# A change to a kernel

A Trainium2 kernel in Tile. Each change is traced through the code before it is run; then its result is given, and at the end why.

## The inputs

From the reference program:

~~~python
D_MODEL = 1024
BATCH = 1
SEQ = 1024
DEPTH = 1
MIX_WIDTH = D_MODEL
GLA_HEADS = 4
GLA_DV = MIX_WIDTH // 2 // GLA_HEADS
GLA_DK = GLA_DV // 2
GLA_GATE_RANK = 16
GLA_GATE_NORM = 16.0
GLA_CHUNK = 64
SWA_HEAD_DIM = 64
SWA_Q_HEADS = MIX_WIDTH // 2 // SWA_HEAD_DIM
SWA_KV_HEADS = 2
SWA_BLOCK = 128
SWA_WINDOW = 128
REL_BUCKETS = 32
REL_MAX_DIST = 128
D_FF = 4 * D_MODEL
NORM_EPS = 1e-6
COL_SIZES = (
    GLA_HEADS * GLA_DK,
    GLA_HEADS * GLA_DK,
    GLA_HEADS * GLA_DV,
    GLA_HEADS * GLA_DV,
    2 * GLA_GATE_RANK,
    SWA_Q_HEADS * SWA_HEAD_DIM,
    SWA_KV_HEADS * SWA_HEAD_DIM,
    SWA_KV_HEADS * SWA_HEAD_DIM,
)
IN_COLS = int(sum(COL_SIZES))
SPLITS = [int(s) for s in np.cumsum(COL_SIZES)[:-1]]
kernel_name = "hybrid_gla_swa_bidir_encoder_layer"
_drawn_inputs = setup_inputs
def setup_inputs(seed: int = 0) -> dict:
    key = jax.random.key(seed)
    ks = jax.random.split(key, 20)
    nrm = lambda k, shape, scale: jax.random.normal(k, shape, jnp.float32) * scale
    gain = lambda k, shape: 1.0 + nrm(k, shape, 0.02)
    gla_w = GLA_HEADS * GLA_DK
    return {
        "x": nrm(ks[0], (BATCH, SEQ, D_MODEL), 1.0),
        "norm_mix_pre": gain(ks[1], (DEPTH, D_MODEL)),
        "w_in": nrm(ks[2], (DEPTH, D_MODEL, IN_COLS), D_MODEL ** -0.5),
        "w_gate_up_fwd": nrm(ks[3], (DEPTH, GLA_GATE_RANK, gla_w), GLA_GATE_RANK ** -0.5),
        "b_gate_fwd": nrm(ks[4], (DEPTH, gla_w), 0.1),
        "w_gate_up_bwd": nrm(ks[5], (DEPTH, GLA_GATE_RANK, gla_w), GLA_GATE_RANK ** -0.5),
        "b_gate_bwd": nrm(ks[6], (DEPTH, gla_w), 0.1),
        "gla_norm": gain(ks[7], (DEPTH, GLA_DV)),
        "swa_sink": nrm(ks[8], (DEPTH, SWA_Q_HEADS), 0.5),
        "rel_bias": nrm(ks[9], (REL_BUCKETS, SWA_Q_HEADS), 0.5),
        "w_out": nrm(ks[10], (DEPTH, MIX_WIDTH, D_MODEL), MIX_WIDTH ** -0.5),
        "norm_mix_post": gain(ks[11], (DEPTH, D_MODEL)),
        "norm_mlp_pre": gain(ks[12], (DEPTH, D_MODEL)),
        "w_up": nrm(ks[13], (DEPTH, D_MODEL, D_FF), D_MODEL ** -0.5),
        "w_down": nrm(ks[14], (DEPTH, D_FF, D_MODEL), D_FF ** -0.5),
        "norm_mlp_post": gain(ks[15], (DEPTH, D_MODEL)),
    }
def setup_inputs(seed=0):
    import zlib
    import numpy as np
    out = dict(_drawn_inputs(seed))
    spreads = {}
    factors = {'gla_norm': 3.692,
     'swa_sink': 64.0,
     'norm_mix_post': 3.788,
     'norm_mlp_pre': 13.79,
     'norm_mlp_post': 17.699}
    for name, (base, spread) in spreads.items():
        noise = np.random.default_rng([zlib.crc32(name.encode()), seed]).standard_normal(out[name].shape)
        drawn = base * np.exp(spread * noise) if base else spread * noise
        out[name] = __import__('jax').numpy.asarray(drawn.astype(out[name].dtype))
    for name, factor in factors.items():
        out[name] = (out[name] * factor).astype(out[name].dtype)
    return out
~~~

## The kernel

This version passes the check below.

~~~python
import math
from contextlib import ExitStack
import numpy as np
import concourse.bass as bass
from concourse import mybir
F32 = mybir.dt.float32
F32R = mybir.dt.float32r
I32 = mybir.dt.int32
AF = mybir.ActivationFunctionType
ALU = mybir.AluOpType
D = 1024
S = 1024
NT = 8
FF = 4096
EPS = 1e-6
BIG = 1e30
C_Q, C_K, C_V, C_GA, C_Z, C_QS, C_KS, C_VS = 0, 256, 512, 1024, 1536, 1568, 2080, 2208
KB = 256
class Stop(Exception):
    pass
def hybrid_layer(tc, x, g_mix_pre, w_in, w_gu_f, b_g_f, w_gu_b, b_g_b, gla_norm, sink, rel_bias, w_out,
                 g_mix_post, g_mlp_pre, w_up, w_down, g_mlp_post, onehot, relmask, out):
    nc = tc.nc
    with ExitStack() as ctx:
        sb = ctx.enter_context(tc.tile_pool(name="sb", bufs=1))
        ps = ctx.enter_context(tc.tile_pool(name="ps", bufs=1, space=bass.MemoryType.PSUM))
        dr = ctx.enter_context(tc.tile_pool(name="dr", bufs=1, space=bass.MemoryType.DRAM))
        BUFS = {"mm": 2, "ga": 2, "tr": 2, "lg": 2}
        def bank(tag, name="bk"):
            return ps.tile([128, 512], F32, tag=tag, bufs=BUFS[tag], name=name)
        def slot(tag, kb, dt, name, bufs=1):
            t = sb.tile([128, int(kb * KB)], dt, tag=tag, bufs=bufs, name=name)
            def cut(off, n, *shape):
                ap = t[:, int(round(off * KB)):int(round(off * KB)) + n]
                if len(shape) == 2:
                    ap = ap.rearrange("p (a b) -> p a b", a=shape[0])
                return ap
            def cut3(off, a, b):
                return cut(off, a * b, a, b)
            cut.three = cut3
            return cut
        cst = slot("cst", 3.25, F32, "cst")
        ident = cst(0, 128)
        wdiag = cst(0.5, 128)
        mask_t = sb.tile([128, 128], I32, name="mask_lt")
        mask_lt = mask_t[:, :]
        so = [1.0]
        def small(n):
            ap = cst(so[0], n)
            so[0] += n / KB
            assert so[0] <= 3.25
            return ap
        gnh = small(1)
        sgn = small(2)
        mhalf = small(8)
        nsink = small(8)
        dsc = small(32).rearrange("p (h n) -> p h n", h=4)
        rings = {}
        def tiny_ring(name, n, w):
            rings[name] = [[small(w) for _ in range(n)], 0]
        tiny_ring("misc", 16, 8)
        tiny_ring("gla", 8, 4)
        tiny_ring("swa", 16, 4)
        def tiny(n=8, ring="misc"):
            r = rings[ring]
            r[1] += 1
            return r[0][r[1] % len(r[0])][:, 0:n]
        nc.scalar.preload_act_table_set("natural_log_exp_and_others")
        nc.gpsimd.memset(ident, 1.0)
        nc.gpsimd.affine_select(out=ident, in_=ident, pattern=[[1, 128]], base=0, channel_multiplier=-1,
                                compare_op=ALU.is_equal, fill=0.0)
        nc.vector.memset(mhalf, -0.5)
        nc.vector.memset(sgn[0:64, 0:1], 1.0 / 16)
        nc.vector.memset(sgn[64:128, 0:1], -1.0 / 16)
        nc.vector.memset(sgn[0:64, 1:2], -1.0 / 16)
        nc.vector.memset(sgn[64:128, 1:2], 1.0 / 16)
        def transpose4(dst_bank, srcs):
            for i, s in enumerate(srcs):
                nc.tensor.transpose(dst_bank[:, i * 128:(i + 1) * 128], s, ident)
        def rstd_of(ss, n=1):
            r = tiny(n)
            nc.gpsimd.tensor_scalar(r, ss, EPS, None, op0=ALU.add)
            nc.gpsimd.tensor_tensor(out=r, in0=r, in1=mhalf[:, 0:n], op=ALU.pow)
            return r
        def raw_tile():
            return slot("raw", 4, F32, "raw", 2)
        w_in_r = w_in[0].rearrange("(kt p) c -> p kt c", p=128)
        def split(raw, hi, lo):
            nc.scalar.copy(hi, raw)
            nc.vector.tensor_sub(lo, raw, hi)
        class Win:
            def fetch(self, cols):
                raw = raw_tile().three(0, 8, 128)
                w = 0
                for c0, n in cols:
                    nc.sync.dma_start(raw[:, :, w:w + n], w_in_r[:, :, c0:c0 + n])
                    w += n
                hi = slot("wh", 4, F32R, "wh", 2).three(0, 8, 128)
                lo = slot("wl", 4, F32R, "wl", 2).three(0, 8, 128)
                split(raw, hi, lo)
                return hi, lo
        uth = [None, None]
        utl = [None, None]
        for hf in range(2):
            uth[hf] = slot(f"U{2 * hf}", 16, F32R, "uth").three(0, 8, 512)
            utl[hf] = slot(f"U{2 * hf + 1}", 16, F32R, "utl").three(0, 8, 512)
        def dense_half(w, half):
            hi, lo = w
            p = bank("mm", "pin")
            n = 0
            for a, b in ((hi, uth[half]), (lo, uth[half]), (hi, utl[half])):
                for kt in range(8):
                    nc.tensor.matmul(p, lhsT=a[:, kt, :], rhs=b[:, kt, :], start=n == 0, stop=n == 23)
                    n += 1
            return p
        e0 = slot("G0", 16, F32, "e0")
        e1 = slot("G1", 16, F32, "e1")
        e2 = slot("G2", 20, F32, "e2")
        e3 = slot("G3", 8, F32R, "e3")
        e4 = slot("S3", 2, F32R, "e4")
        e5 = slot("S0", 16, F32, "e5")
        s2 = slot("S2", 18, F32, "s2")
        win = Win()
        seq = [("ks", [(C_KS, 128)]), ("vs", [(C_VS, 128)])]
        seq += [(f"qs{i}", [(C_QS + 64 * i, 64), (C_QS + 64 * (i + 4), 64)]) for i in range(4)]
        for hp in range(2):
            seq += [(f"k{hp}", [(C_K + 128 * hp, 128)]), (f"q{hp}", [(C_Q + 128 * hp, 128)])]
            seq += [(f"v{h}", [(C_V + 128 * h, 128)]) for h in (2 * hp, 2 * hp + 1)]
        seq += [(f"ga{h}", [(C_GA + 128 * h, 128)]) for h in range(4)]
        queue = []
        nxt = [0]
        def fetch_next():
            if nxt[0] < len(seq):
                queue.append((seq[nxt[0]][0], win.fetch(seq[nxt[0]][1])))
                nxt[0] += 1
        def dense(name):
            nm, w = queue.pop(0)
            assert nm == name, (nm, name)
            r = [dense_half(w, 0), dense_half(w, 1)]
            fetch_next()
            return r
        gb = e0(12, 1024)
        xts = [e0(4 * t, 1024) for t in range(3)] + [e5(4 * t, 1024) for t in range(4)]
        xt = []
        def load_x(t):
            xt.append(xts[t % 7])
            nc.sync.dma_start(xt[t], x[0, t * 128:(t + 1) * 128, :])
        load_x(0)
        nc.sync.dma_start(gb, g_mix_pre.broadcast_to([128, 1024]))
        load_x(1)
        zraw = raw_tile().three(0, 8, 32)
        nc.sync.dma_start(zraw, w_in_r[:, :, C_Z:C_Z + 32])
        zw = e4.three(0, 8, 64)
        nc.scalar.copy(zw[:, :, 0:32], zraw)
        nc.vector.tensor_sub(zw[:, :, 32:64], zraw, zw[:, :, 0:32])
        load_x(2)
        load_x(3)
        for t in range(NT):
            xn = e1(4 * (t % 2), 1024)
            ss = tiny(1)
            nc.scalar.activation(xn, xt[t], AF.Square, scale=1.0 / 32, accum_out=ss)
            r = rstd_of(ss)
            nc.vector.scalar_tensor_tensor(out=xn, in0=xt[t], scalar=r, in1=gb, op0=ALU.mult, op1=ALU.mult)
            for k4 in range(2):
                p = bank("tr", "pxt")
                transpose4(p, [xn[:, (k4 * 4 + j) * 128:(k4 * 4 + j + 1) * 128] for j in range(4)])
                p3 = p.rearrange("p (a b) -> p a b", a=4)
                h_ = uth[t // 4][:, k4 * 4:k4 * 4 + 4, (t % 4) * 128:(t % 4 + 1) * 128]
                l_ = utl[t // 4][:, k4 * 4:k4 * 4 + 4, (t % 4) * 128:(t % 4 + 1) * 128]
                nc.scalar.copy(h_, p3)
                nc.vector.tensor_sub(l_, p3, h_)
            if t == 0:
                for k in range(4, 7):
                    load_x(k)
                fetch_next()
                load_x(7)
            if t == 2:
                fetch_next()
        nc.gpsimd.memset(wdiag, 1.0)
        nc.gpsimd.affine_select(out=wdiag, in_=wdiag, pattern=[[1, 128]], base=0, channel_multiplier=-1,
                                compare_op=ALU.not_equal, fill=2.0)
        nc.gpsimd.memset(mask_lt, 1)
        nc.gpsimd.affine_select(out=mask_lt, in_=mask_lt, pattern=[[1, 128]], base=0, channel_multiplier=-1,
                                compare_op=ALU.is_gt, fill=0)
        nc.gpsimd.memset(dsc, 0.0)
        nc.sync.dma_start(gnh, gla_norm.rearrange("a p -> p a"))
        sk = tiny(8)
        nc.sync.dma_start(sk, sink.broadcast_to([128, 8]))
        nc.vector.tensor_scalar(nsink, sk, -1.0, None, op0=ALU.mult)
        bias = s2.three(0, 8, 384)
        oh = s2(12, 512)[0:32]
        rb = s2(14, 8)[0:32]
        rm = e2(16, 512)[0:8]
        brow = s2(15, 512)[0:8]
        nc.sync.dma_start(oh, onehot)
        nc.sync.dma_start(rb, rel_bias)
        nc.sync.dma_start(rm, relmask.broadcast_to([8, 512]))
        pb = bank("lg", "pb")
        nc.tensor.matmul(pb[0:8, :], lhsT=rb, rhs=oh, start=True, stop=True)
        nc.vector.scalar_tensor_tensor(out=brow, in0=pb[0:8, :], scalar=-1.0, in1=rm, op0=ALU.mult, op1=ALU.add)
        bscr = dr.tile([8, 128 * 512], F32, name="bscr")
        nc.sync.dma_start(bscr.rearrange("h (c j) -> h c j", c=128), brow[:, None, :].broadcast_to([8, 128, 512]))
        for h in range(8):
            src = bscr[h, 127:127 + 511 * 128].rearrange("(c j) -> c j", j=511)[:, 0:384]
            nc.sync.dma_start(bias[:, h, :], src)
        graw = e2.three(14, 4, 128)
        gw = e3.three(4, 4, 128)
        glo = e3.three(6, 4, 128)
        nc.gpsimd.memset(graw[0:96], 0.0)
        for r0 in (0, 32, 64):
            nc.sync.dma_start(graw[r0:r0 + 16, :, 0:64], w_gu_f[0].rearrange("p (h d) -> p h d", h=4))
            nc.sync.dma_start(graw[r0 + 16:r0 + 32, :, 64:128], w_gu_b[0].rearrange("p (h d) -> p h d", h=4))
        nc.sync.dma_start(graw[96:97, :, 0:64], b_g_f.rearrange("a (h d) -> a h d", h=4))
        nc.sync.dma_start(graw[96:97, :, 64:128], b_g_b.rearrange("a (h d) -> a h d", h=4))
        nc.scalar.copy(gw[0:97], graw[0:97])
        nc.vector.tensor_sub(glo[64:97], graw[64:97], gw[64:97])
        nc.scalar.copy(gw[64:96], glo[64:96])
        nc.gpsimd.dma_start(gw[97:98], glo[96:97].bitcast(F32))
        s0 = slot("S0", 16, F32R, "s0")
        s1 = slot("S1", 20, F32R, "s1")
        kkh = [s0(0, 1024), s0(4, 1024)]
        kkl = s0(8, 1024)
        vs = s1(0, 2048).rearrange("p (b k d) -> p b k d", b=8, k=2)
        def evac_ks(half):
            sl = slice(half * 512, half * 512 + 512)
            p = pk[half]
            for kv in range(2):
                for r0 in (64 * kv, 64 - 64 * kv):
                    nc.scalar.copy(kkh[kv][r0:r0 + 64, sl], p[64 * kv:64 * kv + 64, :])
                r0 = 64 * kv
                nc.vector.tensor_sub(kkl[r0:r0 + 64, sl], p[r0:r0 + 64, :], kkh[kv][r0:r0 + 64, sl])
        def evac_vs(half):
            t = e2(16 + 2 * half, 512)
            nc.scalar.copy(t, pv[half])
            p = bank("tr", "pvt")
            transpose4(p, [t[:, j * 128:(j + 1) * 128] for j in range(4)])
            p4 = p.rearrange("p (b k d) -> p b k d", b=4, k=2)
            for kv in range(2):
                hi = vs[:, half * 4:half * 4 + 4, kv, 0:64]
                nc.scalar.copy(hi, p4[:, :, kv, :])
                nc.vector.tensor_sub(vs[:, half * 4:half * 4 + 4, kv, 64:128], p4[:, :, kv, :], hi)
        zf = e1(8, 1024)[0:32]
        zst = e3(0, 1024)
        one = tiny(1)
        ones = e1(8, 1024)[96:98]
        nc.vector.memset(ones, 1.0)
        nc.scalar.copy(zst[96:98], ones)
        def z_half(half):
            sl = slice(half * 512, half * 512 + 512)
            p = bank("mm", "pz")
            for kt in range(8):
                nc.tensor.matmul(p[0:64, :], lhsT=zw[:, kt, :], rhs=uth[half][:, kt, :], start=kt == 0, stop=kt == 7)
                if kt < 7:
                    nc.tensor.matmul(p[0:32, :], lhsT=zw[:, kt, 0:32], rhs=utl[half][:, kt, :], start=False, stop=False)
                if kt == 0:
                    nc.tensor.matmul(p[0:32, :], lhsT=zw[:, 7, 0:32], rhs=utl[half][:, 7, :], start=False, stop=False)
            nc.scalar.copy(zf[:, sl], p[32:64, :])
            nc.vector.tensor_add(zf[:, sl], p[0:32, :], zf[:, sl])
            nc.scalar.copy(zst[0:32, sl], zf[:, sl])
            nc.vector.tensor_sub(zst[32:64, sl], zf[:, sl], zst[0:32, sl])
            nc.scalar.copy(zst[64:96, sl], zf[:, sl])
        wks, wvs = queue.pop(0)[1], queue.pop(0)[1]
        pk, pv = [None, None], [None, None]
        for half in range(2):
            z_half(half)
            pk[half] = dense_half(wks, half)
            if half:
                fetch_next()
            pv[half] = dense_half(wvs, half)
            evac_ks(half)
            evac_vs(half)
        fetch_next()
        scm = e2(12.5, 264)
        scm3 = scm.rearrange("p (c j) -> p c j", j=66)
        nc.vector.memset(scm, 1.0)
        nc.vector.memset(scm3[:, :, 0:1], 0.0)
        LA2 = e2(4, 1056)
        LA = LA2.rearrange("p (c j) -> p c j", j=66)
        W2 = e2(8.25, 1056)
        W = W2.rearrange("p (c j) -> p c j", j=66)
        nc.gpsimd.memset(LA2, 0.0)
        xd = [dr.tile([128, 1024], F32, name=f"xd{h}") for h in range(4)]
        for h in range(4):
            L = e2(16 * (h % 2), 1024)
            gs = []
            for half in range(2):
                g = bank("ga", "pg")
                nc.tensor.matmul(g, lhsT=gw[0:98, h, :], rhs=zst[0:98, half * 512:half * 512 + 512],
                                 start=True, stop=True)
                nc.scalar.activation(L[:, half * 512:half * 512 + 512], g, AF.Abs)
                gs.append(g)
            nc.scalar.activation(L, L, AF.Exp, scale=-1.0)
            nc.scalar.activation(L, L, AF.Ln, bias=1.0)
            L3 = L.rearrange("p (c j) -> p c j", j=64)
            for half in range(2):
                g3 = gs[half].rearrange("p (c j) -> p c j", j=64)
                cs = slice(half * 8, half * 8 + 8)
                for r0, o0 in ((0, 1), (64, 2)):
                    nc.vector.scalar_tensor_tensor(out=LA[r0:r0 + 64, cs, o0:o0 + 64], in0=g3[r0:r0 + 64],
                                                   scalar=0.0, in1=L3[r0:r0 + 64, cs, :],
                                                   op0=ALU.min, op1=ALU.subtract)
            for c in range(4):
                nc.vector.tensor_tensor_scan(W2[:, c * 264:c * 264 + 264], scm, LA2[:, c * 264:c * 264 + 264],
                                             0.0, ALU.mult, ALU.add)
            X4 = L.rearrange("p (n e j) -> p n e j", e=2, j=64)
            W4 = W2.rearrange("p (n e j) -> p n e j", e=2, j=66)
            nc.vector.tensor_sub(X4[:, :, 0, :], W4[:, :, 0, 1:65], W4[:, :, 0, 65:66].broadcast_to([128, 8, 64]))
            nc.scalar.copy(X4[:, :, 1, :], W4[:, :, 1, 1:65])
            dd = tiny(7)
            nc.vector.tensor_add(dd, W4[:, 0:7, 1, 65], W4[:, 1:8, 0, 65])
            nc.scalar.activation(dsc[0:64, h, 0:7], dd[0:64], AF.Exp, scale=1.0 / 16)
            nc.scalar.activation(dsc[64:128, h, 1:8], dd[64:128], AF.Exp, scale=1.0 / 16)
            nc.sync.dma_start(xd[h], L)
        g3 = slot("G3", 8, F32, "g3")
        g1 = slot("G1", 16, F32, "g1")
        st_i = [0]
        def stage():
            st_i[0] += 1
            return g1(4 + 2 * (st_i[0] % 2), 512)
        qsd = [[dr.tile([128, 4, 512], F32, name=f"qsd{kv}{hf}") for hf in range(2)] for kv in range(2)]
        for i in range(4):
            pq = dense(f"qs{i}")
            for half in range(2):
                for kv in range(2):
                    st = stage().bitcast(F32R)
                    a, b = 64 * kv, 64 - 64 * kv
                    nc.scalar.mul(st[a:a + 64], pq[half][a:a + 64, :], -0.125)
                    nc.vector.scalar_tensor_tensor(out=st[b:b + 64], in0=pq[half][a:a + 64, :], scalar=-0.125,
                                                   in1=st[a:a + 64], op0=ALU.mult, op1=ALU.subtract)
                    nc.sync.dma_start(qsd[kv][half][:, i, :], st.bitcast(F32))
        otd = [dr.tile([8, 128, 128], F32, name=f"otd{n}") for n in range(8)]
        s3 = slot("S3", 2, F32, "s3")
        QSR = [s0.three(12, 4, 128), s0.three(14, 4, 128)]
        PR = [s2(12 + 1.5 * i, 384) for i in range(4)]
        PTH = s1(8, 1536).rearrange("p (j c) -> p j c", j=3)
        PTL = s1(14, 1536).rearrange("p (j c) -> p j c", j=3)
        OS = s3(0, 512)
        class Unit:
            def __init__(self, n, kv):
                self.n, self.kv = n, kv
                self.kb0 = max(n - 1, 0)
                self.nk = min(n + 1, 7) - self.kb0 + 1
                self.off = (self.kb0 - (n - 1)) * 128
                self.r0 = 64 * kv
            def load(self):
                n = self.n
                self.qs = QSR[self.kv]
                nc.gpsimd.dma_start(self.qs, qsd[self.kv][n // 4][:, :, (n % 4) * 128:(n % 4) * 128 + 128])
                self.mn, self.e4, self.dn, self.rd = [tiny(4, "swa") for _ in range(4)]
            def logits(self, i):
                kv, a, w = self.kv, self.r0, self.nk * 128
                h = kv * 4 + i
                ks = slice(self.kb0 * 128, self.kb0 * 128 + w)
                pl = bank("lg", "pl")
                nc.tensor.matmul(pl[:, 0:w], lhsT=self.qs[:, i, :], rhs=kkh[kv][:, ks], start=True, stop=False)
                nc.tensor.matmul(pl[:, 0:w], lhsT=self.qs[a:a + 64, i, :], rhs=kkl[a:a + 64, ks],
                                 start=False, stop=True)
                p_ = PR[i][:, 0:w]
                nc.vector.tensor_tensor_reduce(out=p_, in0=pl[:, 0:w], in1=bias[:, h, self.off:self.off + w],
                                               scale=1.0, scalar=nsink[:, h:h + 1], op0=ALU.add, op1=ALU.min,
                                               accum_out=self.mn[:, i:i + 1])
                nc.scalar.activation(p_, p_, AF.Exp, scale=-1.0, bias=self.mn[:, i:i + 1],
                                     accum_out=self.dn[:, i:i + 1])
            def norm(self):
                nsk = nsink[:, self.kv * 4:self.kv * 4 + 4]
                nc.vector.tensor_sub(self.e4, self.mn, nsk)
                nc.scalar.activation(self.e4, self.e4, AF.Exp)
                nc.vector.tensor_add(self.dn, self.dn, self.e4)
                nc.vector.reciprocal(self.rd, self.dn)
                for i in range(4):
                    p_ = PR[i][:, 0:self.nk * 128]
                    nc.vector.tensor_scalar(p_, p_, self.rd[:, i:i + 1], None, op0=ALU.mult)
            def trans(self, i):
                nk = self.nk
                pt = bank("tr", "ppt")
                transpose4(pt, [PR[i][:, j * 128:(j + 1) * 128] for j in range(nk)])
                p3 = pt[:, 0:nk * 128].rearrange("p (j c) -> p j c", j=nk)
                th, tl = [t[:, 0:nk, i * 128:(i + 1) * 128] for t in (PTH, PTL)]
                nc.scalar.copy(th, p3)
                nc.vector.tensor_sub(tl, p3, th)
            def pv(self):
                nk, kv, a = self.nk, self.kv, self.r0
                po = bank("lg", "pvo")
                for j in range(nk):
                    vb = vs[:, self.kb0 + j, kv, :]
                    if j < nk - 1:
                        nc.tensor.matmul(po, lhsT=vb, rhs=PTH[:, j, :], start=j == 0, stop=False)
                        nc.tensor.matmul(po[0:64, :], lhsT=vb[:, 0:64], rhs=PTL[:, j, :], start=False, stop=False)
                    else:
                        nc.tensor.matmul(po[0:64, :], lhsT=vb[:, 0:64], rhs=PTL[:, j, :], start=False, stop=False)
                        nc.tensor.matmul(po, lhsT=vb, rhs=PTH[:, j, :], start=False, stop=True)
                osl = OS[a:a + 64, :]
                nc.scalar.copy(osl, po[64:128, :])
                nc.vector.tensor_add(osl, po[0:64, :], osl)
                nc.sync.dma_start(otd[self.n][4:8, a:a + 64, :].rearrange("i p c -> p i c"),
                                  osl.rearrange("p (i c) -> p i c", i=4))
        units = [Unit(n, kv) for n in range(8) for kv in range(2)]
        uidx = [0]
        def swa_step():
            u = uidx[0]
            uidx[0] += 1
            if u == 0:
                units[0].load()
                for i in range(4):
                    units[0].logits(i)
                units[0].norm()
            if u + 1 < 16:
                units[u + 1].load()
            for i in range(4):
                units[u].trans(i)
                if u + 1 < 16:
                    units[u + 1].logits(i)
            units[u].pv()
            if u + 1 < 16:
                units[u + 1].norm()
        for _ in range(16):
            swa_step()
        gd = dr.tile([4, 128, 1024], F32, name="gd")
        g0 = slot("G0", 16, F32, "g0")
        g2 = slot("G2", 20, F32, "g2")
        QD = [g0(0, 1024), g0(4, 1024)]
        KD = [g0(8, 1024), g0(12, 1024)]
        VT = g1.three(0, 8, 128)
        Xb = g1(8, 1024)
        Eb = g1(12, 1024)
        Tb = [g2.three(0, 4, 128), g2.three(2, 4, 128)]
        KT = [g2.three(4, 4, 128), g2.three(6, 4, 128)]
        KVD = g2.three(8, 8, 128)
        ST = g2.three(12, 8, 128)
        ON = [g2(16, 512), g2(18, 512)]
        VF = [g3(0, 512), g3(2, 512)]
        OG = [g3.three(4, 4, 128), g3.three(6, 4, 128)]
        def proj_qk(hp, name, dst, scale):
            pp = dense(f"{name}{hp}")
            for half in range(2):
                sl = slice(half * 512, half * 512 + 512)
                for j in range(2):
                    r0 = 64 * j
                    nc.scalar.activation(dst[j][r0:r0 + 64, sl], pp[half][r0:r0 + 64, :], AF.Copy, scale=scale)
            for j in range(2):
                r0 = 64 * j
                nc.sync.dma_start(dst[j][64 - r0:128 - r0, :], dst[j][r0:r0 + 64, :])
        def proj_ga(h):
            pg = dense(f"ga{h}")
            for half in range(2):
                st = stage()
                nc.scalar.activation(st, pg[half], AF.Silu)
                nc.sync.dma_start(gd[h, :, half * 512:half * 512 + 512], st)
        def gla_p1(h):
            q_, k_ = QD[h % 2], KD[h % 2]
            pv = dense(f"v{h}")
            for half in range(2):
                t = VF[half]
                nc.scalar.copy(t, pv[half])
                p = bank("ga", "pvt")
                transpose4(p, [t[:, j * 128:(j + 1) * 128] for j in range(4)])
                nc.scalar.copy(VT[:, half * 4:half * 4 + 4, :], p.rearrange("p (a b) -> p a b", a=4))
            nc.sync.dma_start(Xb, xd[h])
            nc.scalar.activation(Eb, Xb, AF.Exp, scale=sgn[:, 0:1])
            nc.scalar.activation(Xb, Xb, AF.Exp, scale=sgn[:, 1:2])
            nc.vector.tensor_mul(q_, q_, Eb)
            nc.vector.tensor_mul(k_, k_, Xb)
            if h == 0:
                nc.vector.memset(ST[0:64, 0, :], 0.0)
                nc.vector.memset(ST[64:128, 7, :], 0.0)
            for half in range(2):
                paf = bank("ga", "paf")
                pab = bank("ga", "pab")
                for j in range(4):
                    c = slice((half * 4 + j) * 128, (half * 4 + j + 1) * 128)
                    o = slice(j * 128, j * 128 + 128)
                    nc.tensor.matmul(paf[:, o], lhsT=k_[0:64, c], rhs=q_[0:64, c], start=True, stop=True)
                    nc.tensor.matmul(pab[:, o], lhsT=k_[64:128, c], rhs=q_[64:128, c], start=True, stop=True)
                T = Tb[half]
                nc.vector.tensor_mul(T, pab.rearrange("p (a b) -> p a b", a=4),
                                     wdiag[:, None, :].broadcast_to([128, 4, 128]))
                nc.vector.copy_predicated(T, mask_lt[:, None, :].broadcast_to([128, 4, 128]),
                                          paf.rearrange("p (a b) -> p a b", a=4))
                pt = bank("ga", "pkt")
                transpose4(pt, [k_[:, (half * 4 + j) * 128:(half * 4 + j + 1) * 128] for j in range(4)])
                nc.scalar.copy(KT[half], pt.rearrange("p (a b) -> p a b", a=4))
                pkv = bank("ga", "pkv")
                for j in range(4):
                    nc.tensor.matmul(pkv[:, j * 128:(j + 1) * 128], lhsT=KT[half][:, j, :],
                                     rhs=VT[:, half * 4 + j, :], start=True, stop=True)
                nc.vector.tensor_mul(KVD[:, half * 4:half * 4 + 4, :], pkv.rearrange("p (a b) -> p a b", a=4),
                                     dsc[:, h, half * 4:half * 4 + 4][:, :, None].broadcast_to([128, 4, 128]))
            for s_ in range(7):
                n = s_
                nc.vector.scalar_tensor_tensor(out=ST[0:64, n + 1, :], in0=ST[0:64, n, :], scalar=dsc[0:64, h, n:n + 1],
                                               in1=KVD[0:64, n, :], op0=ALU.mult, op1=ALU.add)
                n = 7 - s_
                nc.vector.scalar_tensor_tensor(out=ST[64:128, n - 1, :], in0=ST[64:128, n, :],
                                               scalar=dsc[64:128, h, n:n + 1], in1=KVD[64:128, n, :],
                                               op0=ALU.mult, op1=ALU.add)
        def gla_p2(h):
            q_ = QD[h % 2]
            for half in range(2):
                po = bank("ga", "po")
                ss = tiny(4, "gla")
                for j in range(4):
                    n = half * 4 + j
                    o = slice(j * 128, j * 128 + 128)
                    nc.tensor.matmul(po[:, o], lhsT=Tb[half][:, j, :], rhs=VT[:, n, :], start=True, stop=False)
                    nc.tensor.matmul(po[:, o], lhsT=q_[:, n * 128:n * 128 + 128], rhs=ST[:, n, :],
                                     start=False, stop=True)
                on = ON[half]
                for j in range(4):
                    o = slice(j * 128, j * 128 + 128)
                    nc.scalar.activation(on[:, o], po[:, o], AF.Square, accum_out=ss[:, j:j + 1])
                nc.gpsimd.tensor_scalar(ss, ss, 1.0 / 128, EPS, op0=ALU.mult, op1=ALU.add)
                rs = tiny(4, "gla")
                nc.gpsimd.tensor_tensor(out=rs, in0=ss, in1=mhalf[:, 0:4], op=ALU.pow)
                nc.vector.tensor_mul(on.rearrange("p (a b) -> p a b", a=4), po.rearrange("p (a b) -> p a b", a=4),
                                     rs[:, :, None].broadcast_to([128, 4, 128]))
                pt = bank("ga", "pot")
                transpose4(pt, [on[:, j * 128:(j + 1) * 128] for j in range(4)])
                og = OG[half]
                nc.scalar.activation(og, pt.rearrange("p (a b) -> p a b", a=4), AF.Copy, scale=gnh)
                for j in range(4):
                    nc.sync.dma_start(otd[half * 4 + j][h], og[:, j, :])
        for hp in range(2):
            proj_qk(hp, "k", KD, 1.0)
            proj_qk(hp, "q", QD, 0.125)
            for h in (2 * hp, 2 * hp + 1):
                gla_p1(h)
                gla_p2(h)
        for h in range(4):
            proj_ga(h)
        wo_ = [slot(f"U{i}", 16, F32R, f"wo{i}").three(0, 4, 1024) for i in range(4)]
        woh = [wo_[2 * (kt // 4)][:, kt % 4, :] for kt in range(8)]
        wol = [wo_[2 * (kt // 4) + 1][:, kt % 4, :] for kt in range(8)]
        for kt in range(8):
            raw = raw_tile()(0, 1024)
            if kt < 4:
                nc.sync.dma_start(raw, w_out[0, kt * 128:(kt + 1) * 128, :])
            else:
                for j in range(2):
                    r0 = 512 + 64 * (kt - 4 + 4 * j)
                    nc.sync.dma_start(raw[64 * j:64 * j + 64], w_out[0, r0:r0 + 64, :])
            split(raw, woh[kt], wol[kt])
        zth, ztl = [None, None], [None, None]
        OTL = None
        for hf, (a, b, kb) in enumerate((("G0", "G1", 16), ("S0", "S1", 20))):
            zth[hf] = slot(a, 16, F32R, "zth").three(0, 8, 512)
            t = slot(b, kb, F32R, "ztl")
            ztl[hf] = t.three(0, 8, 512)
            if hf:
                OTL = t.three(16, 8, 128)
        b2 = slot("G2", 20, F32, "b2")
        b3 = slot("G3", 8, F32R, "b3")
        OTF = b2.three(0, 8, 128)
        GT = slot("S3", 2, F32, "gt").three(0, 4, 128)
        GB1 = b2(4, 1024)
        GB2 = b2(8, 1024)
        XB = b2(12, 1024)
        TB = b2(16, 1024)
        OTH = [b3.three(0, 8, 128), b3.three(4, 8, 128)]
        hd = [dr.tile([128, 1024], F32, name=f"hd{n}") for n in range(8)]
        def wout(n):
            if n == 0:
                nc.sync.dma_start(GB1, g_mix_post.broadcast_to([128, 1024]))
                nc.sync.dma_start(GB2, g_mlp_pre.broadcast_to([128, 1024]))
            th, tl = OTH[n % 2], OTL
            nc.sync.dma_start(OTF, otd[n].rearrange("k p c -> p k c"))
            nc.sync.dma_start(GT, gd[:, :, n * 128:(n + 1) * 128].rearrange("h p c -> p h c"))
            nc.vector.tensor_mul(OTF[:, 0:4, :], OTF[:, 0:4, :], GT)
            nc.scalar.copy(th, OTF)
            nc.vector.tensor_sub(tl, OTF, th)
            nc.sync.dma_start(XB, x[0, n * 128:(n + 1) * 128, :])
            tg = ("mm", "lg", "ga")[n % 3]
            pm = [bank(tg, "pm0"), bank(tg, "pm1")]
            for c in range(2):
                sl = slice(c * 512, c * 512 + 512)
                for w_ in (woh, wol):
                    for kt in range(8):
                        nc.tensor.matmul(pm[c], lhsT=th[:, kt, :], rhs=w_[kt][:, sl],
                                         start=(w_ is woh and kt == 0), stop=False)
            for c in range(2):
                sl = slice(c * 512, c * 512 + 512)
                for kt in range(8):
                    nc.tensor.matmul(pm[c], lhsT=tl[:, kt, :], rhs=woh[kt][:, sl], start=False, stop=kt == 7)
            s2 = tiny(2)
            for c in range(2):
                nc.scalar.activation(TB[:, c * 512:c * 512 + 512], pm[c], AF.Square, scale=1.0 / 32,
                                     accum_out=s2[:, c:c + 1])
            ss = tiny(1)
            nc.vector.tensor_add(ss, s2[:, 0:1], s2[:, 1:2])
            r = rstd_of(ss)
            for c in range(2):
                sl = slice(c * 512, c * 512 + 512)
                nc.vector.scalar_tensor_tensor(out=TB[:, sl], in0=pm[c], scalar=r, in1=GB1[:, sl],
                                               op0=ALU.mult, op1=ALU.mult)
            nc.vector.tensor_add(XB, XB, TB)
            nc.sync.dma_start(hd[n], XB)
            ss = tiny(1)
            nc.scalar.activation(TB, XB, AF.Square, scale=1.0 / 32, accum_out=ss)
            r = rstd_of(ss)
            nc.vector.scalar_tensor_tensor(out=TB, in0=XB, scalar=r, in1=GB2, op0=ALU.mult, op1=ALU.mult)
            hf, tt = n // 4, n % 4
            for k4 in range(2):
                p = bank("tr", "pzt")
                transpose4(p, [TB[:, (k4 * 4 + j) * 128:(k4 * 4 + j + 1) * 128] for j in range(4)])
                p3 = p.rearrange("p (a b) -> p a b", a=4)
                h_ = zth[hf][:, k4 * 4:k4 * 4 + 4, tt * 128:(tt + 1) * 128]
                l_ = ztl[hf][:, k4 * 4:k4 * 4 + 4, tt * 128:(tt + 1) * 128]
                nc.scalar.copy(h_, p3)
                nc.vector.tensor_sub(l_, p3, h_)
        for n in range(8):
            wout(n)
        acc_ = [slot(f"U{i}", 16, F32, f"acc{i}").three(0, 4, 1024) for i in range(2)]
        ACC = [acc_[t // 4][:, t % 4, :] for t in range(8)]
        ma = [slot("S2", 16, F32R, "ma0"), slot("U2", 16, F32R, "ma1")]
        aslot = [(m(8 * i, 1024), m(8 * i + 4, 1024)) for m in ma for i in range(2)]
        mp = [slot("U3", 16, F32R, "mp0"), slot("G2", 16, F32R, "mp1")]
        mp3 = slot("G3", 8, F32R, "mp2")
        pairs = [None, None] + [(m(8 * i, 1024), m(8 * i + 4, 1024)) for m in mp for i in range(2)]
        pairs.append((mp3(0, 1024), mp3(4, 1024)))
        rt_ = slot("S3", 2, F32, "rt")
        RT = [rt_(0, 512)]
        w_up_r = w_up[0].rearrange("(kt p) c -> p kt c", p=128)
        pr = [0]
        rt_i = [0]
        mmt = ["mm", "lg", "ga", "tr"]
        mm_i = [0]
        def mlp_bank():
            mm_i[0] += 1
            return bank(mmt[mm_i[0] % 4], "pmlp")
        def pair():
            o = pairs[pr[0] % 7]
            pr[0] += 1
            if o is None:
                o = (slot("wh", 4, F32R, "wh", 2)(0, 1024), slot("wl", 4, F32R, "wl", 2)(0, 1024))
            return o
        def fetch_up(f):
            raw = raw_tile().three(0, 8, 128)
            nc.sync.dma_start(raw, w_up_r[:, :, f * 128:(f + 1) * 128])
            hi, lo = [t.rearrange("p (a b) -> p a b", a=8) for t in pair()]
            split(raw, hi, lo)
            return hi, lo
        def fetch_dn(f):
            raw = raw_tile()(0, 1024)
            nc.sync.dma_start(raw, w_down[0, f * 128:(f + 1) * 128, :])
            hi, lo = pair()
            split(raw, hi, lo)
            return hi, lo
        def up(f, w):
            hi, lo = w
            ah, al = aslot[f % 4]
            for half in range(2):
                p = mlp_bank()
                n = 0
                for a, b in ((hi, zth[half]), (lo, zth[half]), (hi, ztl[half])):
                    for kt in range(8):
                        nc.tensor.matmul(p, lhsT=a[:, kt, :], rhs=b[:, kt, :], start=n == 0, stop=n == 23)
                        n += 1
                rt = RT[0]
                rt_i[0] += 1
                sl = slice(half * 512, half * 512 + 512)
                nc.scalar.activation(rt, p, AF.Relu)
                nc.vector.tensor_mul(rt, rt, rt)
                nc.scalar.copy(ah[:, sl], rt)
                nc.vector.tensor_sub(al[:, sl], rt, ah[:, sl])
        def down(g, ws, last):
            if last:
                fa, fb = slot("G0", 16, F32, "fa"), slot("G1", 16, F32, "fb")
                GB3 = fa(0, 1024)
                HB = [fa(4, 1024), fa(8, 1024)]
                nc.sync.dma_start(GB3, g_mlp_post.broadcast_to([128, 1024]))
            for t in range(NT):
                if last:
                    hb = HB[t % 2]
                    nc.sync.dma_start(hb, hd[t])
                for c in range(2):
                    sl = slice(c * 512, c * 512 + 512)
                    p = mlp_bank()
                    n = 0
                    for j, (hi, lo) in enumerate(ws):
                        ah, al = aslot[(2 * g + j) % 4]
                        ts_ = slice(t * 128, t * 128 + 128)
                        for a, b in ((ah, hi), (ah, lo), (al, hi)):
                            nc.tensor.matmul(p, lhsT=a[:, ts_], rhs=b[:, sl], start=n == 0, stop=n == 5)
                            n += 1
                    if g == 0:
                        nc.vector.tensor_copy(ACC[t][:, sl], p)
                    else:
                        nc.vector.tensor_add(ACC[t][:, sl], p, ACC[t][:, sl])
                if last:
                    acc = ACC[t]
                    tmp = fb(4 * (t % 2), 1024)
                    ss = tiny(1)
                    nc.scalar.activation(tmp, acc, AF.Square, scale=1.0 / 32, accum_out=ss)
                    r = rstd_of(ss)
                    nc.vector.scalar_tensor_tensor(out=tmp, in0=acc, scalar=r, in1=GB3, op0=ALU.mult, op1=ALU.mult)
                    nc.vector.tensor_add(tmp, tmp, hb)
                    nc.sync.dma_start(out[0, t * 128:(t + 1) * 128, :], tmp)
        NG = FF // 256
        jobs = [("u", 0), ("u", 1)]
        for g in range(NG):
            if g + 1 < NG:
                jobs += [("u", 2 * g + 2), ("u", 2 * g + 3)]
            jobs += [("d", 2 * g), ("d", 2 * g + 1)]
        fetched = []
        fi = [0]
        def fetch_job():
            if fi[0] < len(jobs):
                k, f = jobs[fi[0]]
                fetched.append(fetch_up(f) if k == "u" else fetch_dn(f))
                fi[0] += 1
        for _ in range(6):
            fetch_job()
        up(0, fetched[0])
        fetch_job()
        up(1, fetched[1])
        fetch_job()
        ji = 2
        for g in range(NG):
            if g + 1 < NG:
                for k in range(2):
                    up(2 * g + 2 + k, fetched[ji])
                    ji += 1
                    fetch_job()
            down(g, [fetched[ji], fetched[ji + 1]], g == NG - 1)
            ji += 2
            fetch_job()
            fetch_job()
def _onehot():
    rel = np.arange(-255, 256)
    nb = 16
    ret = (rel > 0).astype(np.int32) * nb
    n = np.abs(rel)
    me = nb // 2
    large = me + (np.log(np.maximum(n, 1).astype(np.float32) / me) / math.log(128 / me) * (nb - me)).astype(np.int32)
    large = np.minimum(large, nb - 1)
    b = ret + np.where(n < me, n, large)
    oh = np.zeros((32, 512), np.float32)
    oh[b, np.arange(511)] = 1.0
    mask = np.zeros((1, 512), np.float32)
    mask[0, :511] = np.where(n <= 128, 0.0, BIG)
    return oh, mask
_INS = ["x", "norm_mix_pre", "w_in", "w_gate_up_fwd", "b_gate_fwd", "w_gate_up_bwd", "b_gate_bwd", "gla_norm",
        "swa_sink", "rel_bias", "w_out", "norm_mix_post", "norm_mlp_pre", "w_up", "w_down", "norm_mlp_post"]
_OUTS = [((1, S, D), "float32")]
def kernel(**inputs):
    import concourse.bacc as _bacc
    import concourse.tile as _tile
    from concourse.bass_utils import run_bass_kernel_spmd as _run
    nc = _bacc.Bacc("TRN2", target_bir_lowering=False, num_devices=1)
    arrays, args = {}, []
    oh, mask = _onehot()
    named = [(n, np.ascontiguousarray(inputs[n])) for n in _INS] + [("onehot", oh), ("relmask", mask)]
    for name, a in named:
        arrays[f"in_{name}_dram"] = a
        args.append(nc.dram_tensor(f"in_{name}_dram", a.shape, mybir.dt.from_np(a.dtype), kind="ExternalInput").ap())
    for i, (shape, dtype) in enumerate(_OUTS):
        dt = mybir.dt.from_np(np.dtype(dtype))
        args.append(nc.dram_tensor(f"out_{i}_dram", shape, dt, kind="ExternalOutput").ap())
    with _tile.TileContext(nc, schedule_with_timeline_sim=True) as tc:
        hybrid_layer(tc, *args)
    r = _run(nc, [arrays], core_ids=[0])
    return r.results[0]["out_0_dram"]
~~~

## The check

Each version is built for the chip and then run in the instruction-level simulator with its race detector on. The run must end, and the outputs must be finite and agree with the reference within bounds. A version can fail by a data race, a semaphore race, a deadlock, NaN or inf, wrong values, a read of memory that it has not written, or a refusal by the build. The simulator fills memory that was never written with NaN and refuses most reads of bytes that still belong to an earlier tile. Tile gives a tile its slot at its first write; tiles of one tag take their slots in the order in which the code first writes them, while other ready work may be reordered; a deadlock over slots is found when the kernel is built. The race detector takes semaphore waits and drains, with what follows from them, as order. Queue order serves between TensorE's matmuls and transposes, except in the row-tile case below; on another engine it does not order a compute instruction's write after an earlier compute instruction's read, whatever the distance. It also counts as data races, when nothing orders them, two engines on one PSUM bank and 32-partition quadrant, reads included; two matmuls from different row tiles of one tiling mode into one bank and quadrant; and two Pool instructions in which different Q7 cores both read or both write the same 16 partitions, the cores being counted from each operand's start partition. A wait on an engine's compute instruction covers its earlier compute instructions. Most reads of SBUF or PSUM bytes last written under another tensor's name are refused, padding included.

## Change 1, to the kernel above

~~~diff
--- before.py
+++ after.py
@@ -121,11 +121,11 @@
         e5 = slot("S0", 16, F32, "e5")
         s2 = slot("S2", 18, F32, "s2")
         win = Win()
-        seq = [("ks", [(C_KS, 128)]), ("vs", [(C_VS, 128)])]
+        seq = [("vs", [(C_VS, 128)]), ("ks", [(C_KS, 128)]),
+               ("k0", [(C_K, 128)]), ("q0", [(C_Q, 128)]), ("v0", [(C_V, 128)]), ("v1", [(C_V + 128, 128)])]
         seq += [(f"qs{i}", [(C_QS + 64 * i, 64), (C_QS + 64 * (i + 4), 64)]) for i in range(4)]
-        for hp in range(2):
-            seq += [(f"k{hp}", [(C_K + 128 * hp, 128)]), (f"q{hp}", [(C_Q + 128 * hp, 128)])]
-            seq += [(f"v{h}", [(C_V + 128 * h, 128)]) for h in (2 * hp, 2 * hp + 1)]
+        seq += [("k1", [(C_K + 128, 128)]), ("q1", [(C_Q + 128, 128)]),
+                ("v2", [(C_V + 256, 128)]), ("v3", [(C_V + 384, 128)])]
         seq += [(f"ga{h}", [(C_GA + 128 * h, 128)]) for h in range(4)]
         queue = []
         nxt = [0]
@@ -259,16 +259,16 @@
             nc.scalar.copy(zst[0:32, sl], zf[:, sl])
             nc.vector.tensor_sub(zst[32:64, sl], zf[:, sl], zst[0:32, sl])
             nc.scalar.copy(zst[64:96, sl], zf[:, sl])
-        wks, wvs = queue.pop(0)[1], queue.pop(0)[1]
+        wvs, wks = queue.pop(0)[1], queue.pop(0)[1]
         pk, pv = [None, None], [None, None]
         for half in range(2):
             z_half(half)
-            pk[half] = dense_half(wks, half)
+            pv[half] = dense_half(wvs, half)
             if half:
                 fetch_next()
-            pv[half] = dense_half(wvs, half)
+            pk[half] = dense_half(wks, half)
+            evac_vs(half)
             evac_ks(half)
-            evac_vs(half)
         fetch_next()
         scm = e2(12.5, 264)
         scm3 = scm.rearrange("p (c j) -> p c j", j=66)
@@ -318,7 +318,7 @@
             st_i[0] += 1
             return g1(4 + 2 * (st_i[0] % 2), 512)
         qsd = [[dr.tile([128, 4, 512], F32, name=f"qsd{kv}{hf}") for hf in range(2)] for kv in range(2)]
-        for i in range(4):
+        def proj_qs(i):
             pq = dense(f"qs{i}")
             for half in range(2):
                 for kv in range(2):
@@ -413,8 +413,6 @@
             units[u].pv()
             if u + 1 < 16:
                 units[u + 1].norm()
-        for _ in range(16):
-            swa_step()
         gd = dr.tile([4, 128, 1024], F32, name="gd")
         g0 = slot("G0", 16, F32, "g0")
         g2 = slot("G2", 20, F32, "g2")
@@ -519,13 +517,27 @@
                 nc.scalar.activation(og, pt.rearrange("p (a b) -> p a b", a=4), AF.Copy, scale=gnh)
                 for j in range(4):
                     nc.sync.dma_start(otd[half * 4 + j][h], og[:, j, :])
-        for hp in range(2):
-            proj_qk(hp, "k", KD, 1.0)
-            proj_qk(hp, "q", QD, 0.125)
-            for h in (2 * hp, 2 * hp + 1):
-                gla_p1(h)
-                gla_p2(h)
+        def swa(k):
+            for _ in range(k):
+                swa_step()
+        proj_qk(0, "k", KD, 1.0)
+        proj_qk(0, "q", QD, 0.125)
+        gla_p1(0)
+        gla_p2(0)
+        gla_p1(1)
+        gla_p2(1)
+        for i in range(4):
+            proj_qs(i)
+        swa(4)
+        proj_qk(1, "k", KD, 1.0)
+        proj_qk(1, "q", QD, 0.125)
+        gla_p1(2)
+        gla_p2(2)
+        swa(2)
+        gla_p1(3)
+        gla_p2(3)
         for h in range(4):
+            swa(1)
             proj_ga(h)
         wo_ = [slot(f"U{i}", 16, F32R, f"wo{i}").three(0, 4, 1024) for i in range(4)]
         woh = [wo_[2 * (kt // 4)][:, kt % 4, :] for kt in range(8)]
@@ -540,13 +552,10 @@
                     nc.sync.dma_start(raw[64 * j:64 * j + 64], w_out[0, r0:r0 + 64, :])
             split(raw, woh[kt], wol[kt])
         zth, ztl = [None, None], [None, None]
-        OTL = None
         for hf, (a, b, kb) in enumerate((("G0", "G1", 16), ("S0", "S1", 20))):
             zth[hf] = slot(a, 16, F32R, "zth").three(0, 8, 512)
             t = slot(b, kb, F32R, "ztl")
             ztl[hf] = t.three(0, 8, 512)
-            if hf:
-                OTL = t.three(16, 8, 128)
         b2 = slot("G2", 20, F32, "b2")
         b3 = slot("G3", 8, F32R, "b3")
         OTF = b2.three(0, 8, 128)
@@ -555,13 +564,14 @@
         GB2 = b2(8, 1024)
         XB = b2(12, 1024)
         TB = b2(16, 1024)
-        OTH = [b3.three(0, 8, 128), b3.three(4, 8, 128)]
+        OTH = b3.three(0, 8, 128)
+        OTL = b3.three(4, 8, 128)
         hd = [dr.tile([128, 1024], F32, name=f"hd{n}") for n in range(8)]
         def wout(n):
             if n == 0:
                 nc.sync.dma_start(GB1, g_mix_post.broadcast_to([128, 1024]))
                 nc.sync.dma_start(GB2, g_mlp_pre.broadcast_to([128, 1024]))
-            th, tl = OTH[n % 2], OTL
+            th, tl = OTH, OTL
             nc.sync.dma_start(OTF, otd[n].rearrange("k p c -> p k c"))
             nc.sync.dma_start(GT, gd[:, :, n * 128:(n + 1) * 128].rearrange("h p c -> p h c"))
             nc.vector.tensor_mul(OTF[:, 0:4, :], OTF[:, 0:4, :], GT)
@@ -607,6 +617,8 @@
                 nc.scalar.copy(h_, p3)
                 nc.vector.tensor_sub(l_, p3, h_)
         for n in range(8):
+            if n < 6:
+                swa(1)
             wout(n)
         acc_ = [slot(f"U{i}", 16, F32, f"acc{i}").three(0, 4, 1024) for i in range(2)]
         ACC = [acc_[t // 4][:, t % 4, :] for t in range(8)]
~~~

### Trace

1. The diff, hunk by hunk.
 - `seq`: the column fetches are reordered to vs, ks, k0, q0, v0, v1, qs0-3, k1, q1, v2, v3, ga0-3. This touches tags raw, wh and wl.
 - First projections: vs is now popped and computed before ks, with `evac_vs` before `evac_ks`. This touches banks mm and tr.
 - `for i in range(4)` becomes `def proj_qs(i)`, which uses `stage()` in G1 and writes DRAM `qsd`.
 - The block of 16 `swa_step()` calls is removed from its old place.
 - A new schedule calls GLA heads 0 and 1, `proj_qs`, `swa(4)`, heads 2 and 3 with `swa(2)` between them, then `swa(1)` before each `proj_ga`.
 - `OTL` moves from S1 to the second half of G3, and `OTH` becomes single.
 - The `wout` loop gets `swa(1)` for n < 6. This touches S0, S1, S2, S3 and banks lg and tr.

2. Does the queue order match the consumers? `wvs, wks = queue.pop(0)[1], queue.pop(0)[1]` takes vs, then ks. `dense` is then called with k0, q0, v0, v1, qs0-3, k1, q1, v2, v3, ga0-3. That is the order of `seq`, so `assert nm == name` holds throughout. Two prefetches happen in the x loop, two around the vs/ks projections, and one after each `dense`, so the queue is never empty at a pop.

3. Do `pk` and `pv` fit the two mm banks? For each half the tiles in order are `pz`, `pv`, `pk`. For half 0, `pk` takes the slot of `pz`, whose readers are the zf copy and the add, issued earlier. For half 1, `pz` needs the slot of `pv[0]`, which `evac_vs(0)` reads earlier in the code. This closes.

4. Does `stage()` collide with the GLA buffers now that GLA runs first? `g1(4 + 2 * (st_i[0] % 2), 512)` covers KiB 4 to 8 of G1. `VT` covers 0 to 4, `Xb` 8 to 12, `Eb` 12 to 16. They are disjoint, and all are views of one tile `g1`.

 The cross-half subtraction in `proj_qs` writes `st[b:b+64]`, and the first write `st[a:a+64]` fills the rest, so all 128 partitions are written before the DMA. This closes.

5. Are the `swa` counts right? 4 + 2 + 4 (one per `proj_ga`) + 6 = 16, so units 0 to 15 are each stepped once. `wout(n)` reads `otd[n]`, whose rows 4 to 7 come from units 2n and 2n+1. Before `wout(n)` for n < 6, 11 + n units are complete. n = 0 needs 2, n = 5 needs 12 with 16 complete, and n = 7 needs 16 with 16 complete. The DRAM data is therefore ready in program order.

6. `OTH` and `OTL`: `b3.three(0, 8, 128)` is KiB 0 to 4 and `b3.three(4, 8, 128)` is 4 to 8 of an 8 KiB tile, so both fit. With `OTH` single, the copy into `th` for n+1 follows the reads by the matmuls of n, which costs overlap only.

7. Which slots do the late SWA steps share with `wout`? The SWA tiles are `s0` (S0: `kkh`, `kkl`, `QSR`), `s1` (S1: `vs`, `PTH`, `PTL`), `s2` (S2: `bias`, `PR`) and `s3` (S3: `OS`). The `wout` tiles include `GT = slot("S3", 2, F32, "gt")`, `zth[1]` on S0 and `ztl[1]` on S1. Each of these tags has `bufs=1`.

8. S3, first trip. At n = 0 `swa(1)` runs unit 10, then `wout(0)` issues `nc.sync.dma_start(GT, gd[...])`, the first write of tile gt. It can have the slot only when tile s3 is released, and a release depends on all accessors of the tile. Units 11 to 15 run at n = 1 to 5, and each `pv` still does `nc.scalar.copy(osl, po[64:128, :])` with `osl` inside `OS`, which is tile s3. So the first write of gt must come after unit 15's OS accesses, including its DMA to `otd`.

9. Could the scheduler simply move units 11 to 15 ahead of `wout(0)`? Reordering of ready work is allowed, so the tag order decides. Unit 11's `trans(0)` takes `bank("tr", "ppt")`. In the code, `wout(0)` takes `bank("tr", "pzt")` twice before that, and tiles of one tag are first written in code order. So unit 11's `ppt` is first written after both `pzt` tiles of `wout(0)`. Those are transposes of `TB`, which comes from `XB` and `pm`, whose matmuls read `th`. `th` is `nc.scalar.copy(th, OTF)` after `nc.vector.tensor_mul(OTF[:, 0:4, :], OTF[:, 0:4, :], GT)`. So `pzt` needs GT.

10. The chain closes on itself: the gt write waits for the release of s3; that waits for the OS accesses of units 11 to 15; these need `PTH` and `PTL` from `ppt` in tag tr; that waits its turn behind `pzt` of `wout(0)`; that needs `TB`, then `th`, then GT. No engine order or timing is involved, so no schedule escapes it.

11. S1, middle trip n = 4. `wout(4)` first writes `ztl[1]`, while unit 15 at n = 5 still reads `vs` and writes `PTH`. The two `pzt` banks of `wout(4)` cannot be freed until `tensor_sub(l_, p3, h_)` writes `ztl[1]`, and unit 15's `ppt` needs one of them. This is a second cycle of the same kind. S0 is different: its last use is `logits` of unit 15, in step 14 at n = 4 before `wout(4)`, so it does not close a cycle.

12. S2 is reused only by `ma0` in the MLP, after every unit, so it is harmless. G0 to G3 are left by GLA and `proj_ga` before `wout` begins.

13. Weighing: queue order, unit counts, G1 and G3 regions all hold. The S3 cycle is met first and is certain on every schedule, with S1 a second one later. A deadlock over slots is found when the kernel is built, so the forecast is that the build reports one, before any run could show a race or wrong values.

Verdict before the run: it deadlocks (chance of passing: 3 in 100).

### Result

The version deadlocked.

~~~text
DeadlockException: Deadlock detected!
Tile gt_2800 (needed by I-2875, InstDMACopy from kernel.py::576) is waiting for a slot of tag 'S3' of pool 'sb' (bufs=1); all of that tag's slots are held by s3_593.
Tile pl_2986 (needed by I-2987, InstMatmult from kernel.py::355) is waiting for a slot of tag 'lg' of pool 'ps' (bufs=2); all of that tag's slots are held by pl_2964, pl_2975.
Tile raw_3840 (needed by I-3841, InstDMACopy from kernel.py::655) is waiting for a slot of tag 'raw' (without tag= or offset=, a tile's tag is its name) of pool 'sb' (bufs=2); all of that tag's slots are held by raw_3832, raw_3836.
Tile mp0_3816 (needed by I-3834, InstTensorCopy from kernel.py::89) is waiting for a slot of tag 'U3' of pool 'sb' (bufs=1); all of that tag's slots are held by wo3_2757.
If the tiles on a line above must be live at the same time, raise bufs= for their tag or give some of them another tag.
  line 770, in kernel: with _tile.TileContext(nc, schedule_with_timeline_sim=True) as tc:
~~~

## Trying a fix

Steps 8 to 10 found this fault: `gt_2800` at I-2875 waits for S3, held by `s3_593`. Step 11's S1 cycle would follow. GT needs a slot outside the SWA tags; `wh` is idle through `wout`. Unit 15 must precede `wout(4)`.

~~~diff
--- before.py
+++ after.py
@@ -560,5 +560,5 @@
         b3 = slot("G3", 8, F32R, "b3")
         OTF = b2.three(0, 8, 128)
-        GT = slot("S3", 2, F32, "gt").three(0, 4, 128)
+        GT = slot("wh", 2, F32, "gt", 2).three(0, 4, 128)
         GB1 = b2(4, 1024)
         GB2 = b2(8, 1024)
@@ -618,6 +618,6 @@
                 nc.vector.tensor_sub(l_, p3, h_)
         for n in range(8):
-            if n < 6:
-                swa(1)
+            if n < 5:
+                swa(2 if n == 4 else 1)
             wout(n)
         acc_ = [slot(f"U{i}", 16, F32, f"acc{i}").three(0, 4, 1024) for i in range(2)]
~~~

After ga3's projection no code uses `wh` until the MLP, so gt waits on no later unit. The steps still total 4 + 2 + 4 + 6 = 16, and `zth[1]` and `ztl[1]` are first written after unit 15. No space is added, since gt's 2 KiB fits a 4 KiB slot. The MLP's second `wh` tile must wait for `wout(7)`, without a cycle. A race hidden by the deadlock remains the main risk. Chance of passing: 88 in 100.

The patched version passed the check.

The run confirms that moving GT to `wh`, together with taking step 15 ahead of `wout(4)`, cures the fault; the patched version was not run on a chip. Neither hunk was run alone, so the S1 cycle was never shown. Given up is the SWA step between `wout(4)` and `wout(5)`. One of the two `wh` slots is also held until GT's last use, in `wout(7)`.

## Why change 1 failed

With `bufs=1`, a tile's first write needs the old tile released, and a release depends on all accessors, those later in the code included. A cycle closes when a remaining access waits on the new tile, here through the code order of first writes in tag `tr`. Before the change all 16 `swa_step` calls stood ahead of `wout`, so no access to `OS` or `PTH` followed the first write of `GT` or `ztl[1]`.

On a chip. The build stops while the instructions are being ordered, so no program exists and nothing reaches a chip.

The trace in hindsight. Steps 8 to 10 decided the case and hold. The message prints the S3 wait; the link through tag tr is not printed, but the code order gives it. The second cycle, in step 11, follows from the code but no message shows it: the build stopped with the first write of `GT` in `wout(0)` still waiting.

To carry over. When work is interleaved across a phase boundary, check for each tag whether a new tile needs a slot whose old tile still has an access after the new tile's first write in code order. Then check whether that remaining access waits on the new tile, through data, another tag's first-write order or a slot that is still held.
